# A change to a kernel

A Trainium2 kernel in Tile. Each change is traced through the code before it is run; then its result is given, and at the end why.

## The inputs

From the reference program:

~~~python
D_MODEL = 1024
BATCH = 1
SEQ = 2048
DEPTH = 1
HEAD_DIM = 64
N_ATTN_HEADS = 12
ATTN_WIDTH = N_ATTN_HEADS * HEAD_DIM
N_FOURIER_GROUPS = 4
FOURIER_GROUP_DIM = 64
FOURIER_WIDTH = N_FOURIER_GROUPS * FOURIER_GROUP_DIM
MIX_WIDTH = ATTN_WIDTH + FOURIER_WIDTH
IN_PROJ_WIDTH = 3 * ATTN_WIDTH + FOURIER_WIDTH
DILATED_PATTERNS = ((128, 1), (512, 4), (2048, 16))
N_REL_BUCKETS = 32
REL_MAX_DISTANCE = 1024
D_FF = 2816
CONV_WIDTH = 3
EPS = 1e-6
NEG_INF = -1e30
kernel_name = "hymba_dilated_fnet_convglu_block"
_first_inputs = setup_inputs
_narrow_inputs = setup_inputs
~~~

The reference program's inputs, by name, type and shape:

~~~text
x: float32 [1, 2048, 1024]
norm_mix_gain: float32 [1, 1024]
w_in: float32 [1, 1024, 2560]
attn_out_gain: float32 [1, 768]
rel_bias_table: float32 [32, 12]
fourier_w: float32 [1, 4, 64, 64]
fourier_b: float32 [1, 4, 64]
fourier_out_gain: float32 [1, 256]
w_out: float32 [1, 1024, 1024]
norm_ffn_gain: float32 [1, 1024]
w_gate: float32 [1, 1024, 2816]
w_val: float32 [1, 1024, 2816]
conv_w: float32 [1, 3, 2816]
conv_b: float32 [1, 2816]
w_down: float32 [1, 2816, 1024]
final_norm_gain: float32 [1024]
~~~

## The kernel

This version passes the check below. Parts that the changes do not touch are left out, as marked.

~~~python
import math
from contextlib import ExitStack
import numpy as np
import concourse.bass as bass
import concourse.tile as tile
import concourse.bass_isa as bass_isa
from concourse import mybir
F32 = mybir.dt.float32
F16 = mybir.dt.float16
BF16 = mybir.dt.bfloat16
I32 = mybir.dt.int32
AF = mybir.ActivationFunctionType
OP = mybir.AluOpType
# ... lines 14 to 16 left out
S = 2048
D = 1024
NH = 12
HD = 64
NP = NH // 2
KT = D // 128
AW = NH * HD
FW = 256
DFF = 2816
NF = DFF // 128
EPS = 1e-6
NEG = -1e30
IN_W = 3 * AW + FW
VW = 2 * (HD + 1)
RW = HD + 2
# ... lines 32 to 34 left out
def _shape_constants():
    import jax.numpy as jnp
    nb, max_exact, far = 16, 8, 1024
# ... lines 38 to 40 left out
    for b, (_, d) in enumerate(BRANCHES):
# ... lines 42 to 58 left out
    hi = tw.astype(np.float16)
# ... lines 60 to 74 left out
def sub(ap, off, dims):
    return bass.AP(tensor=ap.tensor, offset=ap.offset + off, ap=dims)
class Block:
    def __init__(self, tc, io, dbg=None, pairs=NP, stop=None):
        self.tc, self.nc, self.io = tc, tc.nc, io
        self.dbg = dbg or {}
        self.pairs = pairs
# ... lines 82 to 95 left out
    def split(self, hi, lo, src, scale):
        nc = self.nc
        nc.scalar.activation(hi, src, AF.Copy, scale=scale)
        nc.vector.scalar_tensor_tensor(lo, src, scale, hi, op0=OP.mult, op1=OP.subtract)
    def split_w(self, hi, lo, src, scale):
        nc = self.nc
        nc.vector.tensor_scalar(src, src, scale, None, op0=OP.mult)
        nc.scalar.activation(hi, src, AF.Copy)
        nc.gpsimd.tensor_tensor(lo, src, hi, op=OP.subtract)
    def rstd(self, ss, dim, name, unit2=None):
# ... lines 106 to 108 left out
        if unit2 is None:
# ... lines 110 to 123 left out
    def rsqrt(self, r, v, name):
# ... lines 125 to 130 left out
        for _ in range(3):
            tt(t, r, r, op=OP.mult)
            tt(t, t, v, op=OP.mult)
            nc.vector.scalar_tensor_tensor(r, t, 1.5, r, op0=OP.add, op1=OP.mult)
    def mm3(self, out, lh, ll, rh, rl, first, last):
        t = self.nc.tensor
        t.matmul(out, lh, rh, start=first, stop=False)
# ... lines 138 to 144 stand in the diff
            ec = ctx.enter_context
            self.const = ec(tc.tile_pool(name="const", bufs=1))
            self.dram = ec(tc.tile_pool(name="dram", bufs=1, space=DRAM))
            with self.pool("smK", 1) as self.small:
                self.consts()
            self.attn_d = self.dram.tile([S, AW], F32, name="attn_d")
            self.four_d = self.dram.tile([S, FW], F32, name="four_d")
            self.x2_d = self.dram.tile([S, D], F32, name="x2_d")
            with ExitStack() as mid:
                ec = mid.enter_context
                self.wst = ec(self.pool("wst", 2))
                with self.pool("smA", 3) as self.small:
                    self.mixer()
                if self.stop in ("attn", "mixer"):
                    nc.sync.dma_start(self.out_ap, self.attn_d[:, :self.pairs * 128] if self.stop == "attn" else self.four_d)
                    self.wp.release()
                    return
                self.small = ec(self.pool("smB", 3))
                self.A0 = ec(self.pool("ga", 1)).tile([128, 7, 2, 4, 128], F16, name="A0")
                self.h2T = ec(self.pool("h2", 1)).tile([128, 2, KT, S], F16, name="h2T")
                self.out_proj()
                if self.stop == "x2":
                    nc.sync.dma_start(self.out_ap, self.x2_d)
# ... lines 168 to 171 left out
    def pool(self, name, bufs, space=None, **kw):
        if space is None:
            return self.tc.tile_pool(name=name, bufs=bufs, reuse_waits="tile", **kw)
        return self.tc.tile_pool(name=name, bufs=bufs, space=space, reuse_waits="tile", **kw)
    def consts(self):
        nc, io, c = self.nc, self.io, self.const
        self.eye = c.tile([128, 128], F32, name="eye")
        nc.sync.dma_start(self.eye, io["c_eye"])
        rp = self.tc.alloc_tile_pool(name="rows", bufs=1, side="right", reuse_waits="tile")
        rows = rp.tile([128, 128], F32, name="rows")
        nc.vector.memset(rows, 0.0)
        for r0, n, key, off in ((R_MIX, 8, "norm_mix_gain", 0), (R_ATT, 6, "attn_out_gain", 0),
                                (R_FOU, 2, "fourier_out_gain", 0), (R_FFN, 8, "norm_ffn_gain", 0),
                                (R_CW, 3 * NF, "conv_w", 0), (R_CB, NF, "conv_b", 0)):
            nc.scalar.dma_start(rows[r0:r0 + n], sub(io[key], off, [[128, n], [1, 128]]))
# ... lines 187 to 191 left out
        rp.release()
        vec = self.vec
        gm = c.tile([128, 4], F32, name="gm")
        for j, (a, b) in enumerate(((R_MIX, R_ATT), (R_ATT, R_FOU), (R_FOU, R_FFN), (R_FFN, R_CW))):
# ... lines 196 to 208 left out
    def load_w(self, src, col, width, row_w, kts, tag, up=13, split_pool=None, name=None):
        nc = self.nc
        st = self.wst.tile([128, kts, width], F32, name="wst_" + tag)
        nc.sync.dma_start(st, sub(src, col, [[row_w, 128], [128 * row_w, kts], [1, width]]))
        am = self.small.tile([128, 1], F32, name="am_" + tag)
        nc.vector.tensor_reduce(am, st.rearrange("p k n -> p (k n)"), axis=AX, op=OP.max, apply_absolute_value=True)
        s, inv = self.pow2(am, up, "w" + tag)
        w = split_pool.tile([128, 2, kts, width], F16, name=name or "w_" + tag)
        self.split_w(w[:, 0], w[:, 1], st, s[:, 0:1])
        return w, inv
    def to_T(self, rows_of, dst, kt0, kts, gcol, mk, n_t0, n_t):
        nc = self.nc
        for k in range(kts):
            t = mk()
            for j in range(n_t):
                nc.tensor.transpose(t[:, j * 128:(j + 1) * 128], rows_of[j][:, k * 128:(k + 1) * 128], self.eye)
            sl = slice(n_t0 * 128, (n_t0 + n_t) * 128)
            self.split(dst[:, 0, kt0 + k, sl], dst[:, 1, kt0 + k, sl], t[:, :n_t * 128],
                       self.gs[:, gcol + k:gcol + k + 1])
# ... lines 228 to 233 stand in the diff
            hT = tc.alloc_tile_pool(name="hT", bufs=1, side="right", reuse_waits="tile")
            self.hT = hT.tile([128, 2, KT, S], F16, name="hT")
            self.qkp = ec(self.pool("qkp", 1))
            with self.pool("pv", 1) as pv, self.pool("fu", 1) as fu, self.pool("psS", 1, PSUM) as self.ps:
                self.mm_bufs, self.fu = 8, fu
                wv = self.load_w(io["w_in"], 2 * AW, 256, IN_W, KT, "v", split_pool=pv)
                with self.pool("xr", 1, side="right") as xr:
                    self.x_chunk(xr, 0)
                    wf, finv = self.load_w(io["w_in"], 3 * AW, FW, IN_W, KT, "v", split_pool=xr, name="wf")
                    self.finv = self.const.tile([128, 1], F32, name="finv")
# ... lines 244 to 249 stand in the diff
                            self.x_chunk(xr, c)
                            self.values(pv, wv, 0, range(2 * c, 2 * c + 2))
# ... lines 252 to 258 stand in the diff
                with self.pool("fg", 1, side="right") as fg:
                    v1 = self.v_units(pv, 1)
                    self.fourier(fg, uT, self.finv, v1)
                    for u in v1:
                        u()
# ... lines 264 to 292 stand in the diff
        nc, io, c = self.nc, self.io, self.const
        if True:
            hot = bv.tile([32, 1152], F32, name="hot")
            nc.scalar.dma_start(hot, io["c_hot"])
            tab = bv.tile([32, NH], F32, name="tab")
            nc.scalar.dma_start(tab, io["rel_bias_table"])
            mk = bv.tile([NH, 1152], F32, name="mk")
            nc.scalar.dma_start(mk, sub(io["c_mask"], 0, [[0, NH], [1, 1152]]))
            out = bv.tile([NH, 1152], F32, name="bvo")
            for j in range(3):
                t = self.mmtile()
                sl = slice(j * 384, (j + 1) * 384)
                nc.tensor.matmul(t[:NH, :384], tab, hot[:, sl], start=True, stop=True)
                nc.vector.tensor_tensor(out[:, sl], t[:NH, :384], mk[:, sl], op=OP.add)
# ... lines 307 to 310 left out
            self.spread_bias(0)
    def spread_bias(self, p):
        if p < self.pairs:
            self.dma(self.bias_d[p], sub(self.bias_1, p * 6 * 384, [[0, 128], [1, 6 * 384]]))
    def x_chunk(self, xr, c):
        nc, io = self.nc, self.io
        rows = []
        for j in range(4):
            r0 = (4 * c + j) * 128
            x = xr.tile([128, D], F32, name="x", bufs=5)
            nc.sync.dma_start(x, sub(io["x"], r0 * D, [[D, 128], [1, D]]))
            sq = xr.tile([128, D], BF16, name="sq", bufs=1)
            ss = self.small.tile([128, 1], F32, name="xss")
            nc.scalar.activation(sq, x, AF.Square, accum_out=ss)
            r = self.rstd(ss, D, "xr")
            nc.vector.tensor_scalar(x, x, r, None, op0=OP.mult)
            rows.append(x)
        self.to_T(rows, self.hT, 0, KT, R_MIX, self.mmtile, 4 * c, 4)
    def v_units(self, pv, j):
        wv = self.load_w(self.io["w_in"], 2 * AW + 256 * j, 256, IN_W, KT, "v", split_pool=pv)
        for t2 in range(S // 256):
            yield lambda t2=t2: self.values(pv, wv, j, range(t2, t2 + 1))
    def values(self, pv, wv, j, t2s):
        nc, io, hT = self.nc, self.io, self.hT
# ... lines 335 to 339 left out
        for t2 in t2s:
            o = self.mmtile()
            for a in range(2):
                tok = slice((2 * t2 + a) * 128, (2 * t2 + a + 1) * 128)
                for k in range(KT):
                    self.mm3(o[:, a * 256:(a + 1) * 256], hT[:, 0, k, tok], hT[:, 1, k, tok],
                             w[:, 0, k], w[:, 1, k], k == 0, k == KT - 1)
            v = pv.tile([128, 2, 4, VW], F16, name="vrow", bufs=2)
            nc.gpsimd.memset(v[:, :, :, HD:HD + 1], 1.0)
            nc.gpsimd.memset(v[:, :, :, VW - 1:VW], 0.0)
            for a in range(2):
                oa = o[:, a * 256:(a + 1) * 256].rearrange("p (h d) -> p h d", d=HD)
                self.split(v[:, a, :, 0:HD], v[:, a, :, HD + 1:VW - 1], oa, 2.0 ** -19)
# ... lines 353 to 370 stand in the diff
        nc.vector.tensor_scalar(t, t, self.ginv[:, 0:1], 2.0 ** 38 / 8, op0=OP.mult, op1=OP.mult)
# ... lines 372 to 461 stand in the diff
                R = at.tile([128, 4, 2, RW], F32, name="R0", bufs=7)
                groups = []
                for g in range(2):
# ... lines 465 to 475 stand in the diff
                groups = []
                for g in range(2):
                    tiles = [(4, rho, 2 * g), (4, rho, 2 * g + 1 if g == 0 else "edge")]
                    groups += [(tiles, h, 2 * g, g == 1 and h == 1) for h in range(2)]
                yield R, groups, lambda R=R, rho=rho: self.rows_dma(R, self.acc_d[1], p * S * 2 * RW, 2 * RW, 4, rho,
                                                                    0, slice(0, 3), 3, out=True)
        else:
            for g in range(4):
                R = at.tile([128, 4, 2, RW], F32, name="R", bufs=3)
                tiles = [(16, 4 * g + j, None) for j in range(4)]
# ... lines 486 to 501 stand in the diff
            st, fin = self.pipe.pop(0)
            if st:
# ... lines 504 to 530 stand in the diff
        w = w or row
        L = S // d
        parts = [(slice(0, 128), full, [[d * row, 128], [128 * d * row, full.stop - full.start], [1, w]],
                  (64 + 128 * m0) * d + r)]
        if edge is not None:
            e = slice(edge, edge + 1)
            parts += [(slice(0, 64), e, [[d * row, 64], [1, w]], r),
                      (slice(64, 128), e, [[d * row, 64], [1, w]], (L - 64) * d + r)]
        for pp, tt, dims, tok in parts:
            v = R[pp, tt]
            v = v.rearrange("p t h r -> p t (h r)") if len(dims) == 3 else v.rearrange("p t h r -> p (t h r)")
            m = sub(dst, base + tok * row, dims)
            if out:
# ... lines 544 to 550 stand in the diff
        nk = L // 128
        hs = slice(h * 64, h * 64 + 64)
        def seq(r, j0, n):
            return slice(r + j0 * d, r + (j0 + n - 1) * d + 1, d)
        plan, o = [], 0
        for (_, r, m) in tiles:
            if m is None:
                plan.append((o, 128, 0, [(slice(0, 128), seq(r, 0, 128), seq(r, 0, 128), [r])]))
                o += 128
            elif m == "edge":
                plan.append((o, 128, 64,
                             [(slice(0, 64), seq(r, 0, 64), seq(r, 0, 128), [r * nk]),
                              (slice(64, 128), seq(r, L - 64, 64), seq(r, L - 128, 128), [r * nk + nk - 1])]))
                o += 128
            else:
                plan.append((o, 256, 0,
                             [(slice(0, 128), seq(r, 64 + 128 * m, 128), seq(r, 128 * m, 256),
# ... lines 568 to 574 stand in the diff
            for (o, wd, _, pieces) in plan:
                for (pp, qs, ks, _) in pieces:
                    nc.tensor.matmul(s_ps[pp, o:o + wd], Tq[:, h, qs], Kd[:, h, ks], start=True, stop=False)
                    nc.tensor.matmul(s_ps[pp, o:o + wd], Tq[hs, h, qs], Kl[hs, ks], start=False, stop=True)
            s_sb = at.tile([128, 512], F32, name="s_sb", bufs=4)
            for j, (o, wd, bc, _) in enumerate(plan):
                nm = R[:, t0 + j, h, RW - 1:RW]
                nc.vector.tensor_tensor_reduce(s_sb[:, o:o + wd], s_ps[:, o:o + wd], bias[:, h, bc:bc + wd],
                                               alpha[:, 1:2], 3.0e38, OP.add, OP.min, nm)
            keep["p"] = s_sb
        def expo():
            s_sb = keep["p"]
            for j, (o, wd, _, _) in enumerate(plan):
                nm = R[:, t0 + j, h, RW - 1:RW]
                nc.scalar.activation(s_sb[:, o:o + wd], s_sb[:, o:o + wd], AF.Exp, scale=-1.0, bias=nm)
        def turn():
            pt = ps.tile([128, 512], F32, name="pt", bufs=2)
            for o in range(0, tot, 128):
                nc.tensor.transpose(pt[:, o:o + 128], keep["p"][:, o:o + 128], self.eye)
            pT = at.tile([128, 2, 512], F16, name="pT", bufs=2)
            nc.scalar.activation(pT[:, 0, :tot], pt[:, :tot], AF.Copy, scale=2.0 ** 14)
            keep["pt"], keep["pT"] = pt, pT
        def rest():
            pt, pT = keep["pt"], keep["pT"]
            nc.vector.scalar_tensor_tensor(pT[:, 1, :tot], pt[:, :tot], 2.0 ** 14, pT[:, 0, :tot],
                                           op0=OP.mult, op1=OP.subtract)
        def sums():
            pT = keep["pT"]
            for j0 in range(0, len(plan), 2):
                av = ps.tile([128, 512], F32, name="av", bufs=2)
                for j in range(2):
                    o, wd, _, pieces = plan[j0 + j]
                    a = j * (HD + 1)
                    for (pp, _, _, blocks) in pieces:
                        for i, n in enumerate(blocks):
                            c = slice(o + i * 128 + pp.start, o + i * 128 + pp.stop)
                            d = av[pp, a:a + HD + 1]
                            self.mm3(d, pT[:, 0, c], pT[:, 1, c], vb[:, n, h, :HD + 1], vb[:, n, h, HD + 1:],
                                     i == 0, i == len(blocks) - 1)
                nc.scalar.activation(R[:, t0 + j0:t0 + j0 + 2, h, :HD + 1],
                                     av[:, :2 * (HD + 1)].rearrange("p (j v) -> p j v", j=2), AF.Copy)
        return scores, expo, turn, rest, sums
    def merge(self, p, q4, Rs, eng):
        nc, at, sm = self.nc, self.at, self.small
        V = [R.rearrange("p t h r -> p (t h) r") for R in Rs]
        nm = [v[:, :, RW - 1] for v in V]
        mn = sm.tile([128, 8], F32, name="mn")
        nc.vector.tensor_tensor(mn, nm[0], nm[1], op=OP.min)
        nc.vector.tensor_tensor(mn, mn, nm[2], op=OP.min)
        e = sm.tile([128, 3, 8], F32, name="mg_e")
        for i in range(3):
            nc.vector.tensor_tensor(e[:, i], mn, nm[i], op=OP.subtract)
        nc.scalar.activation(e, e, AF.Exp)
        el = sm.tile([128, 3, 8], F32, name="mg_l")
        for i in range(3):
            nc.vector.tensor_tensor(el[:, i], e[:, i], V[i][:, :, HD], op=OP.mult)
        nc.vector.tensor_tensor(el[:, 0], el[:, 0], el[:, 1], op=OP.add)
        nc.vector.tensor_tensor(el[:, 0], el[:, 0], el[:, 2], op=OP.add)
        rc = sm.tile([128, 8], F32, name="mg_r")
        nc.vector.reciprocal(rc, el[:, 0])
        nc.vector.tensor_scalar(rc, rc, self.v_inv[p // 2], None, op0=OP.mult)
        nc.vector.tensor_tensor(e, e, rc[:, None, :].to_broadcast([128, 3, 8]), op=OP.mult)
        m = at.tile([128, 8, HD], F32, name="mo", bufs=2)
        for i in range(3):
            dst = m if i == 0 else V[i][:, :, :HD]
# ... lines 640 to 647 stand in the diff
            o = self.mmtile()
            for k in range(KT):
                js = slice(j * 128, (j + 1) * 128)
                self.mm3(o, wf[:, 0, k, js], wf[:, 1, k, js], self.hT[:, 0, k, sl], self.hT[:, 1, k, sl],
                         k == 0, k == KT - 1)
            self.split(uT[j][:, 0, sl], uT[j][:, 1, sl], o, 2.0 ** -19)
    def channel_map(self, xr):
        nc, io, sm = self.nc, self.io, self.small
# ... lines 656 to 659 left out
        for g in range(4):
            q = slice((g % 2) * 64, (g % 2) * 64 + 64)
            nc.sync.dma_start(wb[q, g // 2, q], sub(io["fourier_w"], g * 4096, [[64, 64], [1, 64]]))
        cwf = xr.tile([128, 2, 2, 128], F32, name="cwf")
        for j in range(2):
            o = self.mmtile()
# ... lines 666 to 671 left out
        cw = self.fu.tile([128, 2, 2, 2, 128], F16, name="cw")
# ... lines 673 to 675 left out
    def fourier(self, fp, uT, inv, fill):
        nc, io, sm = self.nc, self.io, self.small
# ... lines 678 to 683 left out
        nc.vector.tensor_scalar(self.kap[:, 1:2], self.kap[:, 1:2], math.sqrt(S * 64.0), None, op0=OP.mult)
        nc.vector.tensor_scalar(kp, kp, 1.0 / math.sqrt(S * 64.0), None, op0=OP.mult)
        nc.vector.tensor_tensor(self.kap[:, 2:3], kp, kp, op=OP.mult)
        G = fp.tile([128, 16, 256], F32, name="G")
        X = [G[:, r] for r in range(9)]
        Y = [None] + [G[:, 8 + r] for r in range(1, 8)]
        def residue(r, n):
            tw = fp.tile([128, 2, 2, 128], F16, name="tw", bufs=2)
            nc.scalar.dma_start(tw, io["c_dft"][:, r])
            o = self.mmtile()
            ov = o.rearrange("p (k j n) -> p k j n", k=2, j=2)
            tok = slice(r, S - 15 + r, 16)
            for j in range(2):
                self.mm3(ov[:, :, j], uT[j][:, 0, tok], uT[j][:, 1, tok], cw[:, 0, j], cw[:, 1, j], True, True)
            z = fp.tile([128, 2, 768], F16, name="z", bufs=2)
            self.split(z[:, 0, 256:], z[:, 1, 256:], o, 2.0 ** -20)
            nc.vector.tensor_scalar(z[:, :, :256], z[:, :, 512:], -1.0, None, op0=OP.mult)
            g = self.mmtile()
            self.mm3(g[:, :n], tw[:, 0, 0], tw[:, 0, 1], z[:, 0, 256:256 + n], z[:, 1, 256:256 + n], True, False)
            self.mm3(g[:, :n], tw[:, 1, 0], tw[:, 1, 1], z[:, 0, :n], z[:, 1, :n], False, True)
            return g
        A, B = OP.add, OP.subtract
        tt = nc.vector.tensor_tensor
        for r in range(8):
            u = next(fill, None)
# ... lines 709 to 721 left out
    def dft16(self, fp, X, Y):
        nc, io = self.nc, self.io
# ... lines 724 to 744 left out
        def put(s1, u, v, op):
            o = fp.tile([128, 256], F32, name="fo", bufs=2)
            tt(o, u, v, op=op)
            nc.sync.dma_start(sub(self.four_d, s1 * 128 * FW, [[FW, 128], [1, FW]]), o)
# ... lines 749 to 756 left out
        put(0, E[0], e, A)
        put(8, E[0], e, B)
# ... lines 759 to 795 left out
    def out_weights(self, fp):
        nc, io, sm = self.nc, self.io, self.small
        self.wo_d = self.dram.tile([128, 2, KT, D], F16, name="wo_d")
        self.wo_c = self.const.tile([128, 2], F32, name="wo_c")
        for n in range(2):
            st, am = [], sm.tile([128, 2], F32, name="am_o")
            for i in range(2):
                t = self.wst.tile([128, KT, 256], F32, name="wst_v")
                nc.sync.dma_start(t, sub(io["w_out"], n * 512 + i * 256, [[D, 128], [128 * D, KT], [1, 256]]))
                nc.vector.tensor_reduce(am[:, i:i + 1], t.rearrange("p k n -> p (k n)"), axis=AX, op=OP.max,
                                        apply_absolute_value=True)
                st.append(t)
# ... lines 808 to 810 left out
            for i in range(2):
                w = fp.tile([128, 2, KT, 256], F16, name="wo_s")
                self.split_w(w[:, 0], w[:, 1], st[i], s[:, 0:1])
                for x in range(2):
                    nc.sync.dma_start(self.wo_d[:, x, :, n * 512 + i * 256:n * 512 + (i + 1) * 256], w[:, x])
    def fourier_out(self):
# ... lines 817 to 823 stand in the diff
            if i == 0:
                stat[g] = sm.tile([128, 8], F32, name="fss")
            t = self.wp.tile([128, AW], F32, name="mrow", bufs=4)[:, :512].rearrange("p (j n) -> p j n", j=2)
            self.dma(t, sub(self.four_d, (8 * g + 2 * i) * 128 * FW, [[FW, 128], [128 * FW, 2], [1, FW]]))
            for j in range(2):
                sq = self.wp.tile([128, AW], F32, name="fo", bufs=2)
                nc.scalar.activation(sq[:, :FW], t[:, j], AF.Square, accum_out=stat[g][:, 2 * i + j:2 * i + j + 1])
                rows[8 * g + 2 * i + j] = t[:, j]
        def norm(g):
# ... lines 833 to 835 left out
            r = sm.tile([128, 8], F32, name="frs")
            self.rsqrt(r, ss, "frs")
            nc.vector.tensor_scalar(r, r, self.kap[:, 0:1], None, op0=OP.mult)
            for i in range(8):
# ... lines 840 to 859 stand in the diff
                nc.gpsimd.tensor_tensor(x, x, e, op=OP.add)
# ... lines 861 to 867 stand in the diff
        for c in range(4):
            if c == 2:
                yield lambda: norm(1)
                self.wo = self.wp.tile([128, 2, 6, D], F16, name="wo")
                self.dma(self.wo, self.wo_d[:, :, :6])
            for k in range(2):
                yield lambda c=c, k=k: turn(c, k)
            for t in range(4 * c, 4 * c + 4):
                for n in range(2):
                    yield lambda t=t, n=n: part(t, n)
            if c == 1:
                for i in range(4):
                    load(1, i)
    def tok_dma(self, t, i, dst, w, out=False):
        parts = [(slice(0, 128), 128 * i - 64)] if i else [(slice(0, 64), 0), (slice(64, 128), S - 64)]
        for pp, r0 in parts:
            d = sub(dst, r0 * w, [[w, pp.stop - pp.start], [1, w]])
            a, b = (d, t[pp]) if out else (t[pp], d)
            self.dma(a, b)
    def load_rows(self, c):
        self.rows[c] = [self.wp.tile([128, AW], F32, name="mrow", bufs=4) for _ in range(4)]
        for j in range(4):
            self.tok_dma(self.rows[c][j], 4 * c + j, self.attn_d, AW)
    def turn_rows(self, c, mk):
        nc, sm, rows = self.nc, self.small, self.rows[c]
        ss = sm.tile([128, 4], F32, name="mss")
        for j in range(4):
            sq = self.wp.tile([128, AW], F32, name="fo", bufs=2)
            nc.scalar.activation(sq, rows[j], AF.Square, accum_out=ss[:, j:j + 1])
        nc.vector.tensor_scalar(ss, ss, 1.0 / AW, EPS, op0=OP.mult, op1=OP.add)
        r = sm.tile([128, 4], F32, name="mrs")
        self.rsqrt(r, ss, "mrs")
        for j in range(4):
            nc.vector.tensor_scalar(rows[j], rows[j], r[:, j:j + 1], None, op0=OP.mult)
        self.mTs[c] = self.wp.tile([128, 2, 6, 512], F16, name="mT", bufs=2)
        self.to_T(rows, self.mTs[c], 0, 6, R_ATT, mk, 0, 4)
    def out_proj(self):
        tc, nc, io, sm = self.tc, self.nc, self.io, self.small
        with ExitStack() as ctx:
# ... lines 907 to 911 left out
            def project(c, j):
                mT = mTs[c]
                x = op.tile([128, D], F32, name="x2", bufs=2)
                self.tok_dma(x, 4 * c + j, self.x2_d, D)
                js = slice(j * 128, (j + 1) * 128)
                for n in range(2):
                    ns = slice(n * 512, (n + 1) * 512)
                    o = ps.tile([128, 512], F32, name="o", bufs=4)
                    for k in range(6):
                        self.mm3(o, mT[:, 0, k, js], mT[:, 1, k, js], w[:, 0, k, ns], w[:, 1, k, ns], k == 0, k == 5)
                    nc.vector.scalar_tensor_tensor(x[:, ns], o, self.wo_c[:, n:n + 1], x[:, ns], op0=OP.mult, op1=OP.add)
                self.tok_dma(x, 4 * c + j, self.x2_d, D, out=True)
                sq = op.tile([128, D], BF16, name="sq", bufs=1)
                ss = sm.tile([128, 1], F32, name="xss")
                nc.scalar.activation(sq, x, AF.Square, accum_out=ss)
                r = self.rstd(ss, D, "xr")
                h = op.tile([128, D], F32, name="h2", bufs=6)
# ... lines 929 to 957 left out
    def glu(self):
        tc, nc, io = self.tc, self.nc, self.io
# ... lines 960 to 965 left out
        with ExitStack() as ctx:
# ... lines 967 to 974 left out
            def prod(n, a, b, first=True, last=True, again=False):
                for k in range(4):
                    for (x, y) in ((0, 0), (0, 1), (1, 0)):
                        for c in range(2):
                            sl = slice(c * 512, (c + 1) * 512)
# ... lines 980 to 1055 left out
        nc, io, sm = self.nc, self.io, self.small
        f = self.wst.tile([128, KT, 256], F32, name="wst_v").rearrange("p (s k) n -> p s (k n)", s=4)
# ... lines 1058 to 1072 left out
            g = self.wst.tile([128, KT, 256], F32, name="wst_v").rearrange("p (s k) n -> p s (k n)", s=4)
# ... lines 1074 to 1081 left out
    def parts(self, dst, src):
        hi, lo = [dst[:, :, x].rearrange("p s k n -> p s (k n)") for x in range(2)]
        self.nc.scalar.activation(hi, src, AF.Copy)
        self.nc.gpsimd.tensor_tensor(lo, src, hi, op=OP.subtract)
# ... lines 1086 to 1090 left out
        nc.scalar.activation(t, gt, AF.Identity, scale=cw[:, 1:2], bias=self.vec[:, R_CB + j:R_CB + j + 1])
# ... lines 1092 to 1100 left out
    def down_scale(self, gp, j):
        nc = self.nc
        st = gp.tile([128, D], F32, name="dws")
        nc.sync.dma_start(st, sub(self.io["w_down"], j * 128 * D, [[D, 128], [1, D]]))
        am = self.small.tile([128, 1], F32, name="am_d")
        nc.vector.tensor_reduce(am, st, axis=AX, op=OP.max, apply_absolute_value=True)
# ... lines 1107 to 1109 left out
    def down(self):
        tc, nc, io, sm = self.tc, self.nc, self.io, self.small
        with ExitStack() as ctx:
# ... lines 1113 to 1120 left out
            _, ap = self.pow2(am, 0, "amx", NF)
# ... lines 1122 to 1129 left out
            for c in range(S // 512):
                sl = slice(c * 512, (c + 1) * 512)
                o = [ps.tile([128, 512], F32, name=f"d{i}") for i in range(8)]
                for k in range(NF):
                    at = dp.tile([128, 512], F32, name="at", bufs=6)
                    nc.sync.dma_start(at, self.a_d[k][:, sl])
                    if c == 0:
                        st = dp.tile([128, D], F32, name="dst", bufs=3)
# ... lines 1138 to 1142 left out
                    for i in range(8):
                        js = slice((i // 2) * 128, (i // 2 + 1) * 128)
                        ns = slice((i % 2) * 512, (i % 2 + 1) * 512)
                        self.mm3(o[i], aT[:, 0, js], aT[:, 1, js], w[k][:, 0, ns], w[k][:, 1, ns], k == 0, k == NF - 1)
                for j in range(4):
# ... lines 1148 to 1150 left out
                    for n in range(2):
                        ns = slice(n * 512, (n + 1) * 512)
# ... lines 1153 to 1161 left out
def kernel(**inputs):
# ... lines 1163 to 1165 left out
    arrays, io = {}, {}
    named = {n: np.ascontiguousarray(inputs[n]) for n in _INS}
    named.update(_shape_constants())
    for n, a in named.items():
        arrays[n] = a
        io[n] = nc.dram_tensor(n, a.shape, mybir.dt.from_np(a.dtype), kind="ExternalInput").ap()
    io["out"] = nc.dram_tensor("out", (1, S, D), F32, kind="ExternalOutput").ap()
# ... lines 1173 to 1175 left out
~~~

## The check

Each version is built for the chip and then run in the instruction-level simulator with its race detector on. The run must end, and the outputs must be finite and agree with the reference within bounds. A version can fail by a data race, a semaphore race, a deadlock, NaN or inf, wrong values, a read of memory that it has not written, or a refusal by the build. The simulator fills memory that was never written with NaN and refuses most reads of bytes that still belong to an earlier tile. Tile gives a tile its slot at its first write; tiles of one tag take their slots in the order in which the code first writes them, while other ready work may be reordered; a deadlock over slots is found when the kernel is built.

## Change 1, to the kernel above

~~~diff
--- before.py
+++ after.py
@@ -138,7 +138,14 @@
         t.matmul(out, lh, rl, start=False, stop=False)
         t.matmul(out, ll, rh, start=False, stop=last)
     def dma(self, dst, src):
-        return self.tc.keep_in_program_order(self.nc.sync.dma_start(dst, src))
+        return self.nc.sync.dma_start(dst, src)
+    def in_order(self, i0):
+        last = {}
+        for i in self.nc.cur_bb.bb.instructions[i0:]:
+            if i.engine in last:
+                self.tc.add_manual_dep(i, last[i.engine].name, mybir.DependencyInfo(
+                    mybir.DependencyClass.NoSync, mybir.DependencyReason.DATA), reason="order")
+            last[i.engine] = i
     def run(self):
         tc, nc, io = self.tc, self.nc, self.io
         with ExitStack() as ctx:
@@ -228,6 +235,7 @@
     def mixer(self):
         tc, nc, io = self.tc, self.nc, self.io
         self.v_d = self.dram.tile([S, NP, 2 * VW], F16, name="v_d")
+        self.qk, self.al, self.G = {}, {}, None
         self.acc_d = [None] + [self.dram.tile([NP, S, 2 * RW], F32, name=f"acc_d{b}") for b in (1, 2)]
         with ExitStack() as ctx:
             ec = ctx.enter_context
@@ -244,6 +252,9 @@
                     nc.vector.tensor_copy(self.finv, finv)
                     uT = [fu.tile([128, 2, S], F16, name=f"uT{j}") for j in range(2)]
                     self.values(pv, wv, 0, range(0, 2))
+                    self.qk_load(0)
+                    self.qk_scale(0)
+                    self.qk_split(0)
                     qk = self.qk_units(0)
                     for c in range(4):
                         if c:
@@ -252,7 +263,7 @@
                         self.fourier_in(wf, uT, c)
                         if c == 2:
                             self.channel_map(xr)
-                        for _ in range(10):
+                        for _ in range(16):
                             next(qk)()
                 with self.pool("bv", 1, side="right") as bv:
                     self.bias_vectors(bv)
@@ -264,29 +275,17 @@
                     self.out_weights(fg)
                     for u in self.v_units(pv, 2):
                         u()
+                    if self.pairs > 1:
+                        self.qk_load(1)
+                        self.qk_scale(1)
+                        self.qk_split(1)
             if self.stop == "mixer":
                 self.wp = hT
                 return
             self.at = ec(self.pool("at", 1))
             self.ps = ec(self.pool("psA", 1, PSUM))
             self.mm_bufs = 2
-            self.todo, self.later, self.ahead = [], [], []
-            self.pipe, self.put = [], None
-            self.vb_next = self.v_blocks(0, 2 if self.pairs == 1 else 0)
-            self.bias = {}
-            for b in range(3):
-                self.load_bias(0, b, self.nxt[3])
-            for p in range(self.pairs):
-                self.cur = self.nxt
-                if p + 1 < self.pairs:
-                    fill = self.qk_units(p + 1)
-                else:
-                    hT.release()
-                    self.wp = tc.alloc_tile_pool(name="wp", bufs=1, side="right", reuse_waits="tile")
-                    fill = self.fourier_out()
-                self.attend(p, fill, p + 1 == self.pairs)
-            for _ in range(3):
-                self.step(None, None)
+            self.attention(hT)
     def mmtile(self):
         return self.ps.tile([128, 512], F32, name="mm", bufs=self.mm_bufs)
     def bias_vectors(self, bv):
@@ -353,18 +352,18 @@
             nc.sync.dma_start(sub(self.v_d, t2 * 256 * NP * 2 * VW + j * 4 * VW,
                                   [[NP * 2 * VW, 128], [128 * NP * 2 * VW, 2], [1, 4 * VW]]),
                               v.rearrange("p a h d -> p a (h d)"))
-    def qk_units(self, p):
-        nc, io, qp, hT = self.nc, self.io, self.qkp, self.hT
+    def qk_load(self, p):
         st = self.wst.tile([128, 2, KT, 128], F32, name="wst_v")
         for i in range(2):
-            self.dma(st[:, i], sub(io["w_in"], i * AW + p * 128,
-                                            [[IN_W, 128], [128 * IN_W, KT], [1, 128]]))
+            self.dma(st[:, i], sub(self.io["w_in"], i * AW + p * 128, [[IN_W, 128], [128 * IN_W, KT], [1, 128]]))
+        self.qk_w = st
+    def qk_scale(self, p):
+        nc, st = self.nc, self.qk_w
         am = self.small.tile([128, 2], F32, name="am_qk")
         nc.vector.tensor_reduce(am, st.rearrange("p i k n -> p i (k n)"), axis=AX, op=OP.max, apply_absolute_value=True)
         s, inv = self.pow2(am, 13, "wqk", 2)
-        w = qp.tile([128, 2, 2, KT, 128], F16, name="wqk")
         for i in range(2):
-            self.split_w(w[:, i, 0], w[:, i, 1], st[:, i], s[:, i:i + 1])
+            nc.vector.tensor_scalar(st[:, i], st[:, i], s[:, i:i + 1], None, op0=OP.mult)
         al = self.small.tile([128, 4], F32, name="alpha")
         t = al[:, 0:1]
         nc.vector.tensor_tensor(t, inv[:, 0:1], inv[:, 1:2], op=OP.mult)
@@ -372,90 +371,139 @@
         nc.vector.tensor_scalar(t, t, self.ginv[:, 0:1], None, op0=OP.mult)
         nc.vector.tensor_scalar(al[:, 1:2], t, -1.0, None, op0=OP.mult)
         nc.vector.tensor_scalar(al[:, 2:3].bitcast(I32), t.bitcast(I32), -1, 254 << 23, op0=OP.mult, op1=OP.add)
+        self.al[p] = al
+    def qk_split(self, p):
+        w = self.qkp.tile([128, 2, 2, KT, 128], F16, name="wqk")
+        for i in range(2):
+            self.nc.scalar.activation(w[:, i, 0], self.qk_w[:, i], AF.Copy)
+            self.nc.gpsimd.tensor_tensor(w[:, i, 1], self.qk_w[:, i], w[:, i, 0], op=OP.subtract)
+        self.wqk = w
+    def qk_units(self, p):
+        nc, qp, hT, w = self.nc, self.qkp, self.hT, self.wqk
         Tq = qp.tile([128, 2, S], F16, name="Tq", bufs=2)
         Kd = qp.tile([128, 2, S], F16, name="Kd", bufs=2)
         Kl = qp.tile([128, S], F16, name="Kl", bufs=2)
-        self.nxt = (Tq, Kd, Kl, al)
-        def part(c, i, q):
+        self.qk[p] = (Tq, Kd, Kl)
+        keep = {}
+        def part(c, i, k):
             sl = slice(c * 512, (c + 1) * 512)
-            if q == 0:
-                self.qk_out = self.mmtile()
-            o = self.qk_out
-            ks = ((0, 1), (2, 3), (4, 5), (6,), (7,))[q]
-            for k in ks:
-                self.mm3(o, w[:, i, 0, k], w[:, i, 1, k], hT[:, 0, k, sl], hT[:, 1, k, sl], k == 0, k == KT - 1)
-            if q < 4:
+            if k == 0:
+                keep["o"] = self.mmtile()
+            o = keep["o"]
+            self.mm3(o, w[:, i, 0, k], w[:, i, 1, k], hT[:, 0, k, sl], hT[:, 1, k, sl], k == 0, k == KT - 1)
+            if k < KT - 1:
                 return
             hi = qp.tile([128, 512], F16, name="qkh", bufs=2)
             lo = qp.tile([128, 512], F16, name="qkl", bufs=2) if i == 0 else Kl[:, sl]
             self.split(hi, lo, o, 2.0 ** -19)
             a, b = slice(0, 64), slice(64, 128)
             dst = Tq if i == 0 else Kd
-            self.dma(dst[a, 0, sl], hi[a])
-            self.dma(dst[b, 1, sl], hi[b])
             src = lo if i == 0 else hi
-            self.dma(dst[b, 0, sl], src[a])
-            self.dma(dst[a, 1, sl], src[b])
+            def put():
+                self.dma(dst[a, 0, sl], hi[a])
+                self.dma(dst[b, 1, sl], hi[b])
+                self.dma(dst[b, 0, sl], src[a])
+                self.dma(dst[a, 1, sl], src[b])
+            self.after(1, put)
         for c in range(S // 512):
             for i in range(2):
-                for q in range(5):
-                    yield lambda c=c, i=i, q=q: part(c, i, q)
-    def load_bias(self, p, b, al):
-        nc = self.nc
+                for k in range(KT):
+                    yield lambda c=c, i=i, k=k: part(c, i, k)
+    def after(self, n, fn):
+        if self.G is None:
+            fn()
+        else:
+            self.timers.setdefault(self.G + n, []).append(fn)
+    def load_bias(self, p, b):
         w, off = (256, 0) if b < 2 else (128, 64)
         t = self.at.tile([128, 2, w], F32, name=f"bias{b}", bufs=1 + b // 2)
         for h in range(2):
             base, pitch = p * 128 * 6 * 384 + (3 * h + b) * 384 + 127 + off, 6 * 384 - 1
             self.dma(t[:, h], sub(self.bias_d, base, [[pitch, 128], [1, w]]))
-        nc.vector.tensor_scalar(t, t, al[:, 2:3], None, op0=OP.mult)
         self.bias[p, b] = t
+    def scale_bias(self, p, b):
+        self.nc.vector.tensor_scalar(self.bias[p, b], self.bias[p, b], self.al[p][:, 2:3], None, op0=OP.mult)
     def v_blocks(self, p, b):
         d = BRANCHES[b][1]
-        v = self.at.tile([128, 16, 2, VW], F16, name="vb", bufs=2)
+        v = self.vb[p, b] = self.at.tile([128, 16, 2, VW], F16, name="vb", bufs=2)
         n = S // d // 128
         row = NP * 2 * VW
         for r in range(d) if n > 1 else [0]:
             dims = [[d * row, 128], [128 * d * row, n] if n > 1 else [row, 16], [1, 2 * VW]]
             cnt = n if n > 1 else 16
             self.dma(v[:, r * n:r * n + cnt].rearrange("p n h d -> p n (h d)"),
-                                   sub(self.v_d, p * 2 * VW + r * row, dims))
-        return v
-    def attend(self, p, fill, last):
-        nc, at = self.nc, self.at
-        self.Tq, self.Kd, self.Kl, self.alpha = self.cur
-        self.spread_bias(p + 1)
-        order = (2, 1, 0) if last else (0, 1, 2)
-        count, self.p = 0, p
-        more = p + 1 < self.pairs
-        for b in order:
-            vb, self.vb_next = self.vb_next, None
-            for R, groups, after in self.batches(p, b, last):
-                for tiles, h, t0, done in groups:
-                    if count in (8, 13, 18, 23) and self.todo:
-                        self.todo.pop(0)()
-                    if count in (12, 17, 22, 27) and self.put:
-                        self.put()
-                        self.put = None
-                    self.step(self.group(h, b, vb, tiles, R, t0), after if done else None)
-                    for _ in range(2 if p + 2 == self.pairs and count % 6 == 5 else 1):
-                        u = next(fill, None)
-                        if u:
-                            u()
-                    count += 1
-                    if (count == 3 and self.todo) or (count == 27 and last):
-                        self.ahead.append(self.others(p if count == 27 else p - 1, 0))
-                    if more and count in (26, 30, 38):
-                        self.load_bias(p + 1, {26: 0, 30: 2, 38: 1}[count], self.nxt[3])
-                    if self.vb_next is None and count % 8 == 5:
-                        nb = order.index(b) + 1
-                        if nb < 3:
-                            self.vb_next = self.v_blocks(p, order[nb])
-                        elif more:
-                            self.vb_next = self.v_blocks(p + 1, 2 if p + 2 == self.pairs else 0)
-        for u in fill:
-            u()
-        self.todo, self.later = self.later, []
-    def batches(self, p, b, last):
+                     sub(self.v_d, p * 2 * VW + r * row, dims))
+    def order(self, p):
+        return (2, 1, 0) if p + 1 == self.pairs else (0, 1, 2)
+    def plan(self, p):
+        at = lambda n, fn: self.timers.setdefault(40 * p + n, []).append(fn)
+        n = p + 1
+        last = n == self.pairs
+        if not last:
+            at(0, lambda: self.spread_bias(n))
+            for b, load, scale in ((0, 18, 32), (2, 22, 33), (1, 34, 46)):
+                at(load, lambda b=b: self.load_bias(n, b))
+                at(scale, lambda b=b: self.scale_bias(n, b))
+        if n + 1 < self.pairs:
+            at(4, lambda: self.qk_load(n + 1))
+            at(14, lambda: self.qk_scale(n + 1))
+            at(35, lambda: self.qk_split(n + 1))
+        g = 0
+        for i, b in enumerate(self.order(p)):
+            nxt = (p, self.order(p)[i + 1]) if i < 2 else (n, self.order(n)[0])
+            if nxt[0] < self.pairs:
+                at(g + 4, lambda nxt=nxt: self.v_blocks(*nxt))
+            g += 8 if b == 2 else 16
+        if p:
+            for q4, load, mix in ((0, 3, 8), (1, 4, 13), (2, 14, 18), (3, 19, 23)):
+                at(load, lambda q4=q4: self.others(p - 1, q4))
+                at(mix, lambda q4=q4: self.mix(p - 1, q4, self.nc.gpsimd, 4))
+        if last:
+            for q4, load, mix, put in ((0, 27, 30, 3), (1, 28, 34, 3), (2, 31, 38, 3), (3, 35, 42, 0)):
+                at(load, lambda q4=q4: self.others(p, q4))
+                at(mix, lambda q4=q4, put=put: self.mix(p, q4, self.nc.gpsimd if put else self.nc.vector, put))
+            at(35, lambda: self.load_rows(0))
+            at(39, lambda: self.turn_rows(0, self.mmtile))
+            at(42, lambda: self.load_rows(1))
+    def attention(self, hT):
+        nc, tc = self.nc, self.tc
+        i0 = len(nc.cur_bb.bb.instructions)
+        self.timers, self.pipe, self.R0, self.Ro, self.bias, self.vb = {}, [], {}, {}, {}, {}
+        self.v_blocks(0, self.order(0)[0])
+        for b in range(3):
+            self.load_bias(0, b)
+            self.scale_bias(0, b)
+        self.G = 0
+        for p in range(self.pairs):
+            self.plan(p)
+            fill = self.qk_units(p + 1) if p + 1 < self.pairs else self.fourier
+            count = 0
+            for b in self.order(p):
+                for R, groups, fin in self.batches(p, b):
+                    for tiles, h, t0, done in groups:
+                        for fn in self.timers.pop(self.G, []):
+                            fn()
+                        n = 2 if p + 1 < self.pairs or count % 8 == 7 else 1
+                        us = [u for u in (next(fill, None) for _ in range(n)) if u] if count else []
+                        self.step(self.group(p, h, b, tiles, R, t0), fin if done else None, us)
+                        self.G += 1
+                        count += 1
+                        if p + 2 == self.pairs and count == 36:
+                            assert next(fill, None) is None
+                            hT.release()
+                            self.wp = tc.alloc_tile_pool(name="wp", bufs=1, side="right", reuse_waits="tile")
+                            self.fourier = self.fourier_out()
+        us = list(self.fourier)
+        for _ in range(4):
+            for fn in self.timers.pop(self.G, []):
+                fn()
+            self.step(None, None, us)
+            us = []
+            self.G += 1
+        assert not self.timers
+        self.G = None
+        self.in_order(i0)
+    def batches(self, p, b):
         at = self.at
         if b == 0:
             for q4 in range(4):
@@ -465,11 +513,8 @@
                     m = 4 * q4 + 2 * g - 1
                     tiles = [(1, 0, m if m >= 0 else "edge"), (1, 0, m + 1)]
                     groups += [(tiles, h, 2 * g, g == 1 and h == 1) for h in range(2)]
-                if last:
-                    after = lambda p=p, q4=q4, R=R: self.mix_last(p, q4, R)
-                else:
-                    after = lambda p=p, q4=q4, R=R: self.later.append(lambda: self.mix(p, q4, R, nc_eng=self.nc.gpsimd))
-                yield R, groups, after
+                self.R0[p, q4] = R
+                yield R, groups, None
         elif b == 1:
             for rho in range(4):
                 R = at.tile([128, 4, 2, RW], F32, name="R", bufs=3)
@@ -486,16 +531,17 @@
                 yield R, [(tiles, h, 0, h == 1) for h in range(2)], lambda R=R, g=g: self.dma(
                     sub(self.acc_d[2], p * S * 2 * RW + 4 * g * 2 * RW, [[16 * 2 * RW, 128], [1, 4 * 2 * RW]]),
                     R.rearrange("p t h r -> p (t h r)"))
-    def step(self, stages, after):
-        self.pipe.append((stages, after))
-        due = lambda back: self.pipe[-1 - back][0] if len(self.pipe) > back else None
-        old = due(2)
+    def step(self, stages, fin, units):
+        self.pipe.append((stages, fin))
+        old = self.pipe[-3][0] if len(self.pipe) > 2 else None
         if old:
             old[2]()
         if stages:
             stages[0]()
         if old:
             old[3]()
+        for u in units[:1]:
+            u()
         if stages:
             stages[1]()
         if len(self.pipe) > 3:
@@ -504,27 +550,22 @@
                 st[4]()
             if fin:
                 fin()
+        for u in units[1:]:
+            u()
     def others(self, p, q4):
-        out = []
+        out = self.Ro[p, q4] = []
         for b in (1, 2):
             o = self.at.tile([128, 4, 2, RW], F32, name=f"Ro{b}", bufs=2)
             self.rows_dma(o, self.acc_d[b], p * S * 2 * RW, 2 * RW, 1, 0, *self.rows0(q4))
             out.append(o)
-        return out
-    def mix_last(self, p, q4, R):
-        self.mix(p, q4, R, nc_eng=self.nc.vector if q4 == 3 else self.nc.gpsimd)
-        self.put()
-        if q4 == 1:
-            self.load_rows(0)
-        elif q4 == 2:
-            self.turn_rows(0, self.mmtile)
-        elif q4 == 3:
-            self.load_rows(1)
-    def mix(self, p, q4, R, nc_eng):
-        Ro = self.ahead.pop(0)
-        if q4 + 1 < 4:
-            self.ahead.append(self.others(p, q4 + 1))
-        self.put = self.merge(p, q4, [R] + Ro, nc_eng)
+    def mix(self, p, q4, eng, put):
+        m = self.merge(p, q4, [self.R0.pop((p, q4))] + self.Ro.pop((p, q4)), eng)
+        store = lambda: self.rows_dma(m.rearrange("p (t h) r -> p t h r", h=2), self.attn_d, p * 128, AW, 1, 0,
+                                      *self.rows0(q4), out=True, w=128)
+        if put:
+            self.after(put, store)
+        else:
+            store()
     def rows0(self, q4):
         return (0, slice(1, 4), 0) if q4 == 0 else (4 * q4 - 1, slice(0, 4), None)
     def rows_dma(self, R, dst, base, row, d, r, m0, full, edge, out=False, w=None):
@@ -544,7 +585,7 @@
                 self.dma(m, v)
             else:
                 self.dma(v, m)
-    def group(self, h, b, vb, tiles, R, t0):
+    def group(self, p, h, b, tiles, R, t0):
         nc, at, ps = self.nc, self.at, self.ps
         d = BRANCHES[b][1]
         L = S // d
@@ -568,7 +609,7 @@
                                [r * nk + m, r * nk + m + 1])]))
                 o += 256
         tot = plan[-1][0] + plan[-1][1]
-        Tq, Kd, Kl, alpha, bias = self.Tq, self.Kd, self.Kl, self.alpha, self.bias[self.p, b]
+        (Tq, Kd, Kl), alpha, bias, vb = self.qk[p], self.al[p], self.bias[p, b], self.vb[p, b]
         keep = {}
         def scores():
             s_ps = ps.tile([128, 512], F32, name="s", bufs=2)
@@ -640,8 +681,7 @@
             eng.tensor_tensor(dst, V[i][:, :, :HD], e[:, i, :, None].to_broadcast([128, 8, HD]), op=OP.mult)
             if i:
                 eng.tensor_tensor(m, m, dst, op=OP.add)
-        return lambda: self.rows_dma(m.rearrange("p (t h) r -> p t h r", h=2), self.attn_d, p * 128, AW, 1, 0,
-                                     *self.rows0(q4), out=True, w=128)
+        return m
     def fourier_in(self, wf, uT, c):
         sl = slice(c * 512, (c + 1) * 512)
         for j in range(2):
@@ -817,7 +857,7 @@
         nc, io, sm = self.nc, self.io, self.small
         w = self.qkp.tile([128, 2, 2, KT, 128], F16, name="wqk").rearrange("p x i k n -> p x i (k n)")
         self.dma(w, self.wo_d[:, :, 6:])
-        mT = [self.qkp.tile([128, 2, S], F16, name=n, bufs=2) for n in ("Tq", "Kd")]
+        mT = []
         self.mTs, self.rows = {}, {}
         rows, stat = {}, {}
         def load(g, i):
@@ -840,20 +880,28 @@
                 t = rows[8 * g + i]
                 nc.vector.tensor_scalar(t, t, r[:, i:i + 1], None, op0=OP.mult)
         def turn(c, k):
+            if not mT:
+                mT.extend(self.qkp.tile([128, 2, S], F16, name=n, bufs=2) for n in ("Tq", "Kd"))
             t = self.mmtile()
             for j in range(4):
                 nc.tensor.transpose(t[:, j * 128:(j + 1) * 128], rows[4 * c + j][:, k * 128:(k + 1) * 128], self.eye)
             sl = slice(c * 512, (c + 1) * 512)
             self.split(mT[k][:, 0, sl], mT[k][:, 1, sl], t, self.gs[:, R_FOU + k:R_FOU + k + 1])
+        xs = {}
+        def x_load(i):
+            xs[i] = self.wst.tile([128, KT, 256], F32, name="wst_v").rearrange("p (j k) n -> p j (k n)", j=2)
+            self.dma(xs[i], sub(io["x"], 2 * i * 128 * D, [[D, 128], [128 * D, 2], [1, D]]))
         def part(t, n):
             if n == 0 and t % 2 == 0:
-                self.xp = self.wst.tile([128, KT, 256], F32, name="wst_v").rearrange("p (j k) n -> p j (k n)", j=2)
-                self.dma(self.xp, sub(io["x"], t * 128 * D, [[D, 128], [128 * D, 2], [1, D]]))
+                if t == 0:
+                    x_load(0)
+                if t < 14:
+                    x_load(t // 2 + 1)
             o = self.mmtile()
             ts_, ns = slice(t * 128, (t + 1) * 128), slice(n * 512, (n + 1) * 512)
             for k in range(2):
                 self.mm3(o, mT[k][:, 0, ts_], mT[k][:, 1, ts_], w[:, 0, k, ns], w[:, 1, k, ns], k == 0, k == 1)
-            x = self.xp[:, t % 2, ns]
+            x = xs[t // 2][:, t % 2, ns]
             if n:
                 e = self.wp.tile([128, AW], F32, name="fo", bufs=2)[:, :512]
                 nc.scalar.activation(e, o, AF.Copy, scale=self.wo_c[:, n:n + 1])
@@ -861,7 +909,8 @@
             else:
                 nc.vector.scalar_tensor_tensor(x, o, self.wo_c[:, n:n + 1], x, op0=OP.mult, op1=OP.add)
             if n == 1 and t % 2 == 1:
-                self.dma(sub(self.x2_d, (t - 1) * 128 * D, [[D, 128], [128 * D, 2], [1, D]]), self.xp)
+                self.after(1, lambda: self.dma(sub(self.x2_d, (t - 1) * 128 * D, [[D, 128], [128 * D, 2], [1, D]]),
+                                               xs[t // 2]))
         for i in range(4):
             load(0, i)
         yield lambda: norm(0)
~~~

### Trace

1. Hunks in order.
 - `dma` drops `keep_in_program_order`. `in_order` adds a NoSync edge from each instruction to the previous one on its engine.
 - `mixer` gains `self.qk`, `self.al`, `self.G`; qk load, scale and split for pair 0; 16 units per chunk; the same for pair 1; then `attention(hT)`.
 - `qk_units` is split in four (tags `wst_v`, `alpha`, `wqk`, `Tq`, `Kd`, `Kl`, `qkh`, `qkl`), with stores deferred through `after`.
 - Bias loads, bias scaling and v blocks become timers (`bias0..2`, `vb`).
 - `plan` and `attention` hold the schedule in `G`.
 - `batches` keeps `R0[p, q4]`; `step` places units; `others`, `mix` and `merge` change their hand-over.
 - `fourier_out`: late `mT`, two x tiles ahead through `x_load` (tag `wst_v`), and the x2 store put off by one `G`.

2. Group counts. Pattern 0 gives 4 q4 × 2 g × 2 h = 16, pattern 1 gives 16, pattern 2 gives 4 × 2 = 8, so a pair has 40 groups and pair p starts at G = 40p. `step` appends and pops when `len(self.pipe) > 3`, so the sums of group k are issued in step k+3, after the timers of G = k+3.

3. Mixer. Does `range(16)` match the generator? 4 chunks × 2 × 8 = 64 units and 4 × 16 = 64. `after` with `self.G is None` calls at once. `self.wqk` comes from `qk_split(0)` before the first `next`. This closes.

4. Is `wqk` (one slot) free for `qk_split` at 35? Units go two per group from count 1, so units 63 and 64 run at count 32, and their store runs at 33. `qk_split(n + 1)` at 35 comes later, and the assert at `count == 36` meets an exhausted generator. `Tq` of pair p+1 is written from about 40p+5; the older tile's last scores were at 40p-1. Closes.

5. `alpha` (pool `smA`, three slots): pair p+2's is written at 40p+14 and replaces pair p-1's, last read by scores at 40p-1 or earlier. `bias0` is reloaded at 18 after groups 0–15; `bias1` at 34 after 16–31, and scaled at G = 6 of the next pair, before its first use at 16, or 8 in the last pair. `bias2` has two slots. Closes.

6. `vb`, two slots: loads at `g + 4`. The outgoing tile's last sums are at g+2 (for g = 16, group 15 at step 18, load at 20). In the last order the loads are at 4 and 12, with old sums ending at 2 and 10. Closes.

7. `fourier_out` in pair 5. Which units are fetched together? `n` is 2 only where `count % 8 == 7`, and count 0 fetches none. The generator yields norm(0), two turns, then parts:
 - count 1: norm(0); counts 2 and 3: turn(0,0), turn(0,1)
 - count 4: part(0,0); count 5: part(0,1); count 6: part(1,0)
 - count 7: part(1,1) and part(2,0), both at G = 207.
 The pairs at counts 15, 23 and 31 are units 16/17, 25/26 and 34/35, with no code between their yields. 38 + 4 = 42 units, so the generator ends at count 38 and `list(self.fourier)` is empty.

8. Does the x2 store come before the x tile that takes its slot? `self.wst = ec(self.pool("wst", 2))` gives `wst_v` two slots. part(0,0) runs `x_load(0)` and `x_load(1)`, so both are taken; earlier qk tiles have had their last reads.
 At G = 207 part(1,1) meets `if n == 1 and t % 2 == 1` and runs `self.after(1, ...)`, so the store from `xs[0]` is only queued for G = 208. In the same step `for u in units[1:]` runs part(2,0), where `t < 14` holds and `x_load(2)` allocates a third `wst_v` tile and issues its DMA.
 The program order on sync is therefore load of `xs[2]`, then store of `xs[0]`.

9. Can scheduling save that? The load of `xs[2]` is the tile's first write and needs a slot. `xs[0]` is released only after all its accessors, the store included; `xs[1]` is still to be read by part(2,·) and part(3,·), and its own store is later too.
 Without further edges the store could be moved ahead. But `self.in_order(i0)` covers everything issued in `attention`, and `self.tc.add_manual_dep(i, last[i.engine].name, ...)` ties each sync instruction to the one before it. The store must follow the load, and the load waits for the store. Both go through `self.dma`, hence `nc.sync`. The cycle is in the build's own graph.

10. Other store positions: part(5,1) is the second unit at count 15, its store fires at 16 before part(6,0). part(9,1) is at count 25, part(10,0) at 26, timers first. Only the join at count 7 breaks.

11. Are `mix` timers of the last pair late enough? Pattern 0 runs at offsets 24–39. q4 = 0 is groups 24–27, and the sums of 27 are issued in step 30. `at(mix, ...)` with mix = 30 fires before step 30. `merge` then reads `V[i][:, :, HD]` of `R0`, whose t = 2..3, h = 1 part has not been written by this tile. The offsets 34, 38 and 42 have the same distance (groups 31, 35, 39). This is a second fault: a read of stale or unwritten bytes, seen when the simulator runs.

12. `others` for the last pair at 27: pattern 1's last rows are stored at step 26, so that order closes. `R0` with seven slots: at group 12 pair p-1 still holds three, since its first was mixed at 8; 3 + 4 = 7. `mrow`: `load_rows(0)` at 35 follows turn(3,1) at 31. `load_rows(0)` needs tokens 0–447 and the last 64, stored by q4 = 0 at 33. Closes.

13. Weighing. Two faults stand. The early `mix` would be a refused read in simulation. The slot cycle between the load of `xs[2]` and the store of `xs[0]` holds on every schedule because the edges fix the sync order, and a deadlock over slots is found when the kernel is built, before simulation. The forecast is that the build reports a deadlock.

Verdict before the run: it deadlocks (chance of passing: 3 in 100).

### Result

The version deadlocked.

~~~text
DeadlockException: Deadlock detected!
Tile wst_v_12642 (needed by I-12643, InstDMACopy from kernel.py::141) is waiting for a slot of tag 'wst_v' (without tag= or offset=, a tile's tag is its name) of pool 'wst' (bufs=2); all of that tag's slots are held by wst_v_12452, wst_v_12454.
Tile R_12854 (needed by I-12872, InstCustomDveAnt from kernel.py::623) is waiting for a slot of tag 'R' (without tag= or offset=, a tile's tag is its name) of pool 'at' (bufs=3); all of that tag's slots are held by R_12420, R_12537, R_12652.
If the tiles on a line above must be live at the same time, raise bufs= for their tag or give some of them another tag.
  line 1222, in kernel: with tile.TileContext(nc) as tc:
~~~

## Trying a fix

Steps 8 and 9 found it: `wst_v_12642` is `xs[2]`, and `wst_v_12452` and `wst_v_12454` are `xs[0]` and `xs[1]`; the `R` line follows from the blocked sync order. The load moves to the next unit. Step 11's early `mix` timers move by one as well.

~~~diff
--- before.py
+++ after.py
@@ -460,5 +460,5 @@
                 at(mix, lambda q4=q4: self.mix(p - 1, q4, self.nc.gpsimd, 4))
         if last:
-            for q4, load, mix, put in ((0, 27, 30, 3), (1, 28, 34, 3), (2, 31, 38, 3), (3, 35, 42, 0)):
+            for q4, load, mix, put in ((0, 27, 31, 3), (1, 28, 35, 3), (2, 31, 39, 3), (3, 35, 43, 0)):
                 at(load, lambda q4=q4: self.others(p, q4))
                 at(mix, lambda q4=q4, put=put: self.mix(p, q4, self.nc.gpsimd if put else self.nc.vector, put))
@@ -893,8 +893,8 @@
             self.dma(xs[i], sub(io["x"], 2 * i * 128 * D, [[D, 128], [128 * D, 2], [1, D]]))
         def part(t, n):
-            if n == 0 and t % 2 == 0:
-                if t == 0:
+            if t % 2 == 0:
+                if t == 0 and n == 0:
                     x_load(0)
-                if t < 14:
+                if t < 14 and n == 1:
                     x_load(t // 2 + 1)
             o = self.mmtile()
~~~

`part(2, 1)` runs at G = 208, after that group's timers issued the store of `xs[0]`, so load 2 follows it. Mixes at 31, 35, 39 and 43 follow the sums; at 31 and 35 each is registered before the `others` that takes its `Ro` slot. The first store at 34 precedes `load_rows(0)` at 35, and the fourth closing iteration pops 243. The risk left is a fault in lines left out or one that the deadlock hid. Chance of passing: 85 in 100.

The patched version passed the check.

The patch cures both the slot cycle that the run showed and the early `mix`, by the code. The run confirms the two hunks together on the checker, not on a chip. No run tested the `mix` hunk alone, so a refused read with the old offsets stays unproven. Given up is lead: each `x_load` except `x_load(0)` comes one part later, and the last pair's mixes one group later. The chained order and deferred stores stay.

## Why change 1 failed

A tile's first write waits for the last use of the tile whose slot it takes. Where both are on one queue whose order is fixed, that last use must also be issued first. Before the change, `part` stored `self.xp` at once, ahead of the next load, so two units in one step could not reverse them. Likewise, each last-pair `mix` ran as `after`, behind the group's sums, not on a timer ahead of them.

On a chip. The build stops while the instructions are being ordered, so no program exists and nothing reaches a chip.

The trace in hindsight. The forecast was right, and steps 8 and 9 decided it. The recount confirms 42 units and count 7 as the only pairing that breaks. Step 1 is loose where it says two x tiles ahead: `x_load(t // 2 + 1)` runs one tile ahead of the one in use, so two are live. The verdict does not rest on it. The result confirms the slot cycle but does not settle step 11: the build stopped before simulation. By the code its offsets are one group early for all four mixes. The patched version moves them to 31, 35, 39 and 43, so it no longer has that fault; whether the simulator would have refused the read was not run.

To carry over. Where a queue is chained in program order, check for every load that takes a used slot that the old tile's uses on that queue, deferred stores included, are issued before it. A deferred store can fall behind such a load in the same step, as here, or in any later step within the delay.
